# A change to a kernel

A Trainium2 kernel in raw Bass. Each change is traced through the code before it is run; then its result is given, and at the end why.

## The inputs

From the reference program:

~~~python
D_MODEL = 1024
BATCH = 1
SEQ = 512
DEPTH = 1
DEC_BATCH = 8
DEC_SEQ = 8
PAST_LEN = 4096
PAGE_SIZE = 128
EPS = 1e-6
D_FF = ((8 * D_MODEL // 3 + 127) // 128) * 128
GLA_WIDTH = D_MODEL // 2
GLA_HEADS = 4
GLA_DV = GLA_WIDTH // GLA_HEADS
GLA_DK = GLA_DV // 2
GLA_QK_WIDTH = GLA_HEADS * GLA_DK
GLA_GATE_RANK = 16
GLA_TAU = 16.0
GLA_CHUNK = 16
S5_WIDTH = D_MODEL - GLA_WIDTH
S5_P = 16
S5_GROUPS = S5_WIDTH // S5_P
S5_N = 64
S5_DT_MIN = 0.001
S5_DT_MAX = 0.1
MIX_WIDTH = GLA_WIDTH + S5_WIDTH
CROSS_HEADS = 4
CROSS_DH = D_MODEL // CROSS_HEADS
MEM_LEN = 256
IN_SIZES = (GLA_QK_WIDTH, GLA_QK_WIDTH, GLA_WIDTH, GLA_GATE_RANK, GLA_WIDTH, S5_WIDTH)
IN_WIDTH = sum(IN_SIZES)
SPLIT_POINTS = tuple(int(s) for s in np.cumsum(IN_SIZES)[:-1])
kernel_name = "hymba_gla_s5_macaron_decode_step"
~~~

The reference program's inputs, by name, type and shape:

~~~text
x_prompt: float32 [1, 512, 1024]
x_sample: float32 [8, 8, 1024]
state_gla: float32 [1, 8, 4, 64, 128]
state_s5_re: float32 [1, 8, 32, 64]
state_s5_im: float32 [1, 8, 32, 64]
cache_mem_k: float32 [1, 8, 256, 4, 256]
cache_mem_v: float32 [1, 8, 256, 4, 256]
mem_prompt: float32 [1, 256, 1024]
g_ffn1: float32 [1, 1024]
w_ffn1_gu: float32 [1, 1024, 5632]
w_ffn1_down: float32 [1, 2816, 1024]
g_mix: float32 [1, 1024]
w_in: float32 [1, 1024, 2064]
w_gla_gate: float32 [1, 16, 256]
b_gla_gate: float32 [1, 256]
g_gla_out: float32 [1, 128]
s5_lambda_re: float32 [1, 32, 64]
s5_lambda_im: float32 [1, 32, 64]
s5_log_dt: float32 [1, 32]
s5_b_re: float32 [1, 32, 64, 16]
s5_b_im: float32 [1, 32, 64, 16]
s5_c_re: float32 [1, 32, 16, 64]
s5_c_im: float32 [1, 32, 16, 64]
s5_d: float32 [1, 32, 16]
s5_w_glu: float32 [1, 32, 16, 16]
s5_b_glu: float32 [1, 32, 16]
w_out: float32 [1, 1024, 1024]
g_cross: float32 [1, 1024]
g_mem: float32 [1, 1024]
w_cq: float32 [1, 1024, 1024]
w_ckv: float32 [1, 1024, 2048]
w_co: float32 [1, 1024, 1024]
g_ffn2: float32 [1, 1024]
w_ffn2_gu: float32 [1, 1024, 5632]
w_ffn2_down: float32 [1, 2816, 1024]
g_final: float32 [1024]
~~~

## The kernel

This version passes the check below. Parts that the changes do not touch are left out, as marked.

~~~python
import math
from contextlib import ExitStack
import concourse.bass as bass
from concourse import mybir
F32 = mybir.dt.float32
F32R = mybir.dt.float32r
I32 = mybir.dt.int32
ALU = mybir.AluOpType
ACT = mybir.ActivationFunctionType
AX = mybir.AxisListType.X
P = 128
D = 1024
KD = D // P
TP, NB, BT = 512, 8, 8
TS = NB * BT
T = TP + TS
TH = T // 2
NT = (T + P - 1) // P
# ... lines 19 to 24 left out
CH = 64
# ... lines 26 to 32 left out
CD = 256
# ... lines 34 to 39 left out
C_ID, C_SCAN, C_MASK, C_CHUNK, C_BATCH = 0, P, P + T, P + T + 7 * CH, P + T + 7 * CH + C5P
C_END = C_BATCH + NB
G_FFN1, G_MIX, G_CROSS, G_FFN2, G_FINAL, G_MEM = range(6)
def hymba_kernel(nc, A, O, consts):
    with ExitStack() as ctx:
# ... lines 45 to 50 left out
        def S(name):
            if name not in sems:
                sems[name] = ctx.enter_context(nc.semaphore(name))
            return sems[name]
        cst = sb("cst", [P, C_END])
        ident = cst[:, C_ID:C_ID + P]
# ... lines 57 to 60 left out
        mean_d, mean_dv = sb("mean_d", [P, P]), sb("mean_dv", [P, P])
        gains = sb("gains", [P, 6, KD])
        eps = sb("eps", [P, 1])
# ... lines 64 to 66 left out
        xh = sb("xh", [P, KD, T], F32R)
        xl = sb("xl", [P, KD, T], F32R)
# ... lines 69 to 75 left out
        sq = sb("sq", [P, 2, T])
        R = sb("R", [P, T])
        gua = sb("gua", [P, 3, T])
        gs, us, act = (gua[:, i, :] for i in range(3))
        mst = sb("mst", [P, 6])
# ... lines 81 to 95 left out
        def bank(b, *dims, at=0, rows=P):
            n = 1
            for d in dims:
                n *= d
            v = PS[0:rows, :, :].rearrange("p b n -> p (b n)")[:, b * 512 + at:b * 512 + at + n]
            if len(dims) == 1:
                return v
            names = "abcd"[:len(dims)]
            return v.rearrange(f"p ({' '.join(names)}) -> p {' '.join(names)}",
                               **{k: d for k, d in zip(names[1:], dims[1:])})
# ... lines 106 to 141 left out
        x0s = view(AR, 4160, NB, G)
        dd = AR[0:P5, 4416:4416 + G]
        prep = AR[:, 4448:5120]
        WT = view(AR, 5120, G, L5, P5)
        Kt = AR[0:P5, 5120:9216].rearrange("p (g j) -> p g j", g=G)
# ... lines 147 to 152 stand in the diff
        UT = AR[0:C5, 8 * T:8 * T + 4096].rearrange("p (g s q) -> p g s q", g=G, s=L5)
        zin = view(Hs, 0, G, C5P)
        zz = view(Hs, 2048, G, C5P)
        dw_buf = [view(Hs, 8192 + 512 * i, 448) for i in range(2)]
        Y2 = Hs[0:C5, 0:4096].rearrange("p (t j) -> p t j", t=L5)
# ... lines 158 to 161 left out
        sig, sog = view(MM, 1280, T), gs
# ... lines 163 to 165 left out
        KVN = view(MM, 4096, 2, 2 * D)
        mh = view(ARr, 8 * T, KD, M)
        ml = view(ARr, 0, KD, M)
        mnat = view(MM, 2048, 2, D)
        msq = view(MM, 0, D)
# ... lines 171 to 173 left out
        KB = [view(Hs, 2048 * i, 2, D) for i in range(4)]
        KB += [view(Xs, 4096, 2, D), view(Xs, 6144, 2, D), KB[0], KB[1]]
        VB = [KB[2], KB[3], KB[4], KB[5], view(MM, 0, 2, D), view(MM, 2048, 2, D), view(AR, 2048, 2, D), KB[4]]
# ... lines 177 to 184 left out
        PTz = view(AR, 0, 2, H, NB, 4 * BT)
        ROWS = dict(prompt=(1, 2, 4, 5), decode=(3, 6))
        EXPS = dict(prompt=(4, 8, 12, 17), decode=(13, 18))
        TURNS = dict(prompt=(1, 2, 3, 5), decode=(4, 6))
        yy = PR[:, 0:8, :]
# ... lines 190 to 197 stand in the diff
            at = cols
            if len(cols) == 3:
                c0, c1, step = cols
                at = [(i // 2) * step + (c0, c1)[i % 2] for i in range(nblk)]
            groups.append(dict(kind=kind, src=src, n=nblk, K=K, row0=row0, at=at, n0=n0, **kw))
        def ffn(which):
            f0 = 0
            for i, nf in enumerate(FGROUPS):
                add("gu", A[f"w_ffn{which}_gu"], 2 * nf, KD, 0, (f0 * P, F + f0 * P, P), f0=f0 + (which - 1) * FT)
                add("down", A[f"w_ffn{which}_down"], KD, nf, f0 * P, (0, P, 2 * P),
# ... lines 208 to 210 left out
        add("proj", A["w_in"], 8, KD, 0, [D + RANK + (4 + i) * P for i in range(4)] + [i * P for i in range(4)])
        add("proj", A["w_in"], 8, KD, 0, [(4 + i) * P for i in range(4)] + [D + RANK + i * P for i in range(4)])
        add("kv", A["w_ckv"], 16, KD, 0, (0, P, 2 * P))
        add("down", A["w_out"], KD, KD, 0, (0, P, 2 * P), norm=2, half=False)
        add("q", A["w_cq"], KD, KD, 0, (0, P, 2 * P))
        add("down", A["w_co"], KD, KD, 0, (0, P, 2 * P), norm=3, half=False)
        ffn(2)
        W_IN, KV, W_OUT, W_Q, W_O, FFN2 = 6, 8, 9, 10, 11, 12
        blocks = [(g, i) for g in groups for i in range(g["n"])]
# ... lines 220 to 226 stand in the diff
        mm_done = S("mm_done")
        ps_free = S("ps_free")
        sq_ready, acc_ready = S("sq_ready"), S("acc_ready")
        x_hi, x_lo = S("x_hi"), S("x_lo")
        acc_zero = S("acc_zero")
        ss, rt, r_ready = S("ss"), S("rt"), S("r_ready")
        g_scaled, g_act, u_scaled, hid, hid_hi, hid_lo = (S(n) for n in (
            "g_scaled", "g_act", "u_scaled", "hid", "hid_hi", "hid_lo"))
# ... lines 235 to 249 left out
        def _(e):
            def load_x(k):
                e.dma_start(xin[:, 0:4, k * P:(k + 2) * P],
                            A["x_prompt"][0, :, k * P:(k + 2) * P].rearrange("(n p) d -> p n d", p=P)).then_inc(kb_in[k // 2], 16)
            def parameters(i):
                with nc.allow_non_contiguous_dma(reason="16-column rows of w_in, small parameters"):
                    if i == 1:
                        for a in range(2):
                            e.dma_start(nat2[0:G, 0, a * 64:(a + 1) * 64], A["s5_lambda_re"][0]).then_inc(S("d_s5"), 16)
                            e.dma_start(nat2[0:G, 1, a * 64:(a + 1) * 64], A["s5_lambda_im"][0]).then_inc(S("d_s5"), 16)
                        e.dma_start(sm[:, 0, :], A["s5_log_dt"].broadcast_to([P, G])).then_inc(S("d_s5"), 16)
                    if 2 <= i <= 3:
# ... lines 262 to 265 left out
                        e.dma_start(nat[:, :, 64 * a:64 * a + 64],
                                    A[("s5_c_re", "s5_c_im")[a]][0].rearrange("(j g) p n -> (g p) j n", j=4)).then_inc(S("d_s5"), 16)
                    if i == 4:
                        e.dma_start(dd, A["s5_d"][0].rearrange("g p -> p g")).then_inc(S("d_s5"), 16)
                        for a, nm in enumerate(("state_s5_re", "state_s5_im")):
                            part = A[nm][0].rearrange("(j b) g n -> (b g) j n", j=2)
                            e.dma_start(x0n[:, :, 64 * a:64 * a + 64], part).then_inc(S("x0n_in"), 16)
                            e.dma_start(x0sn[:, :, 64 * (1 - a):64 * (1 - a) + 64], part).then_inc(S("x0n_in"), 16)
                    if i == 5:
                        e.dma_start(wzg, A["w_in"][0, :, D:D + RANK].rearrange("(k p) r -> p k r", p=P)).then_inc(S("wzg_in"), 16)
                        e.dma_start(wgate[0:RANK, :], A["w_gla_gate"][0]).then_inc(S("d_gla"), 16)
                        e.dma_start(bgate, A["b_gla_gate"][0].rearrange("(f p) -> p f", p=P)).then_inc(S("d_gla"), 16)
                        e.dma_start(ggla, A["g_gla_out"][0].rearrange("(p a) -> p a", a=1)).then_inc(S("d_gla"), 16)
                        e.dma_start(bglu, A["s5_b_glu"][0].rearrange("(j g) p -> (g p) j", j=4)).then_inc(S("glu_in"), 16)
            def load(n):
                g, i = blocks[n]
                K, col = g["K"], g["at"][i]
                if n >= 4:
                    e.wait_ge(w_lo, n - 1)
# ... lines 285 to 303 stand in the diff
                kv_src = A["cache_mem_k" if n < NB else "cache_mem_v"][0, n % NB]
# ... lines 305 to 310 stand in the diff
                if n % 2:
                    parameters((n - 3) // 2)
                s0 = 2 * (n - groups[W_IN]["n0"] - 5)
                if 0 <= s0 < L5:
                    e.wait_ge(S("tt_zero"), 1)
# ... lines 316 to 318 left out
                if n == groups[KV]["n0"] + 5:
                    e.wait_ge(mm_done, groups[KV]["n0"] + 2)
                    for f in range(2):
                        e.dma_start(S0[:, f, :, :], A["state_gla"][0, :, 2 * f:2 * f + 2].rearrange("b q d e -> (q d) b e")).then_inc(S("s0_in"), 16)
# ... lines 323 to 346 left out
            for n in range(groups[W_O]["n0"] + 4, len(blocks)):
                load(n)
# ... lines 349 to 353 left out
            e.wait_ge(y_out, 16 * NT)
        @block.gpsimd
        def _(e):
            e.memset(mean_d[:], 1.0 / D).then_inc(s_const, 1)
            e.memset(mean_dv[:], 1.0 / DV).then_inc(s_const, 1)
            e.memset(eps[:], EPS).then_inc(s_const, 1)
# ... lines 360 to 374 stand in the diff
            def own(ins):
                mark(ins, "pool_own")
            def mul(o, a, b):
                own(TTT(o, a, b, ALU.mult))
            def poly(o, x, coeffs):
                own(TSC(o, x, coeffs[0], coeffs[1], ALU.mult, ALU.add))
                for c in coeffs[2:]:
                    mul(o, o, x)
                    own(TSC(o, o, c, None, ALU.add))
            def exp(o, x, k, pw):
                own(TSC(x, x, 88.0, -87.0, ALU.min, ALU.max))
                own(TSC(k, x, 1.4426950408889634, ROUND, ALU.mult, ALU.add))
                own(TSC(k, k, -ROUND, None, ALU.add))
                for part in (LN2_HI, LN2_LO):
                    own(TSC(pw, k, -part, None, ALU.mult))
                    own(TTT(x, x, pw, ALU.add))
                poly(o, x, [1.0 / math.factorial(i) for i in range(8, -1, -1)])
                own(TSC(k, k, 127.0, 8388608.0, ALU.add, ALU.mult))
# ... lines 393 to 405 left out
            def s5_parameters():
                dt, dr, th, mag, r8, sn, cs, lr, li, t0, t1, t2, fr, fi = (sm[:, i, :] for i in range(14))
                e.wait_ge(S("prep_in"), 9)
# ... lines 409 to 476 left out
                own(TTT(s1[0:64], s1[0:64], t8[0:64], ALU.subtract))
                own(TTT(s1[64:128], s1[64:128], t8[64:128], ALU.add))
                def double():
# ... lines 480 to 483 left out
                    own(TSC(t2, t2, -0.5, 1.5, ALU.mult, ALU.add))
# ... lines 485 to 490 left out
                for w in (1, 2, 4, 8, 16, 32):
                    times(tc[:, :, w:2 * w], sg[:, :, w:2 * w], tc[:, :, 0:w], sg[:, :, 0:w], wide(cs, w), wide(sn, w),
                          view(AR, 0, G, w), view(AR, 2048, G, w))
                    if w < 32:
# ... lines 495 to 501 stand in the diff
            e.memset(TT, 0.0).then_inc(S("tt_zero"), 1)
            e.wait_ge(ps_free, groups[W_IN]["n0"] + 8)
            mark(TSC(PR[:, 4:6, :], PR[:, 4:6, :], DK ** -0.5, None, ALU.mult), "q_ok")
            e.wait_ge(S("cst_in"), 48)
# ... lines 506 to 519 left out
            sums(2)
            e.wait_ge(mm_done, groups[W_Q]["n0"] + 2)
            own(e.memset(qz, 0.0))
            e.wait_ge(ps_free, groups[W_O]["n0"] + 2)
# ... lines 524 to 528 left out
            e.memset(PTz, 0.0).then_inc(S("ptz_zero"), 1)
            sums(3)
            sums(4)
        @block.tensor
        def _(e):
# ... lines 534 to 542 stand in the diff
                    if ready:
# ... lines 544 to 550 stand in the diff
                        inside[0]()
                    if each:
                        each(i)
                last.then_inc(mm_done, 1)
# ... lines 555 to 597 stand in the diff
                    last = e.transpose(bank(5, P, at=j * P), nat[:, j, :], ident)
                last.then_inc(S("c_mm"), 1)
                e.wait_ge(S("x0n_in"), 64)
                for j in range(2):
                    e.transpose(bank(6, P, at=j * P), x0n[:, j, :], ident)
                    last = e.transpose(bank(6, P, at=256 + j * P), x0sn[:, j, :], ident)
                last.then_inc(S("x0_mm"), 1)
            def s5_matrices():
                e.wait_ge(S("wt_ok"), 1)
                e.wait_ge(S("ca_ok"), 1)
                for r in range(8):
# ... lines 609 to 611 left out
                    for j in range(4):
                        last = e.transpose(bank(4 + r % 2, P, at=j * P), WT[:, 4 * r + j, :, :].rearrange("p s q -> p (s q)"), ident)
                    last.then_inc(S("win_mm"), 1)
                    for j in range(4):
                        g = 4 * r + j
                        last = mm(bank(6 + r % 2, P, at=j * P, rows=P5), Bb[:, g, :],
# ... lines 618 to 642 left out
            def turn_u(s):
                if s == 0:
                    e.wait_ge(ps_free, groups[W_IN]["n0"] + 6)
# ... lines 646 to 694 left out
            def turn_z(s):
                if s == 0:
# ... lines 697 to 700 left out
                    e.transpose(bank(6, P, at=2 * P, rows=G), sm[:, 14, :], ident).then_inc(S("s1_mm"), 1)
# ... lines 702 to 706 left out
            def turn_v(j):
                if j == 0:
                    e.wait_ge(ps_free, groups[W_IN + 1]["n0"] + 6)
# ... lines 710 to 720 left out
            def glu(f):
                if f == 0:
# ... lines 723 to 725 left out
                    e.wait_ge(S("vtok_ok"), NT)
# ... lines 727 to 764 left out
            for b in range(16):
                dense(n0 + b, b % 2, KD, xh, xl, ready=(x_lo, 8) if b == 0 else None,
                      inside=(lambda: rms(1), KD - 3) if b == 0 else None, each=lambda i: beside(b, i))
            def heads(f):
                return ((2 * f, 0), (2 * f + 1, DK))
            def level(r):
                if r == 0:
                    e.wait_ge(S("q_ok"), 1)
                    e.wait_ge(S("memx_lo"), KD)
                    e.wait_ge(ps_free, groups[KV]["n0"] + 2)
# ... lines 775 to 812 left out
            def chunk_states(f):
                e.wait_ge(S("ktok_ok"), NT)
# ... lines 815 to 905 left out
            def mix_half(b, half):
                n = n0 + b
                e.wait_ge(w_lo, n + 3)
                e.wait_ge(ps_free, n + 1)
# ... lines 910 to 935 left out
            e.wait_ge(ps_free, n0 + 3)
            for i in range(2, groups[W_Q]["n"]):
                dense(n0 + i, i % 2, KD, xh, xl, each=turn_kv if i == 2 else None)
            def prompt_scores(j):
                if j:
                    e.wait_ge(S("exp_ok"), EXPS["prompt"][j - 1])
                else:
                    e.wait_ge(ps_free, groups[W_O]["n0"] + 2)
# ... lines 944 to 965 left out
            def turn_keys(b):
                e.wait_ge(kb_in[b % 4], 16 * (b // 4 + 2))
# ... lines 968 to 993 left out
            def decode_values(c):
                e.wait_ge(S("pt_ok"), TURNS["decode"][c])
                for b in range(4 * c, 4 * c + 4):
                    e.wait_ge(kb_in[b % 4], 16 * (b // 4 + 4))
# ... lines 998 to 1047 left out
            def turn_out(j, k0, k1):
                w = min(P, T - j * P)
                for k in range(k0, k1):
                    e.wait_ge(S("yy_ok"), k + 1)
                    last = e.transpose(bank(YB[j], P, at=k * P, rows=w), yy[:, k, j * P:j * P + w], ident)
                return last
            e.wait_ge(ss, 4)
            e.wait_ge(r_ready, 4)
            turn_out(0, 0, KD - 1)
# ... lines 1057 to 1063 stand in the diff
            for j in range(3):
                turn_out(j, KD - 1, KD).then_inc(S("y_tr"), 1)
            for j in range(3, NT):
                e.wait_ge(S("yo_d" if j == 3 else "yo_a"), 1)
                turn_out(j, 0, KD).then_inc(S("y_tr"), 1)
        @block.scalar
        def _(e):
            mark = Mark(e)
            def conv(n):
                if n >= len(blocks):
                    return
                K = blocks[n][0]["K"]
                e.wait_ge(raw_in[n % 4], 16 * (n // 4 + 1))
                e.wait_ge(mm_done, n + 1)
                e.activation(wh[:, n % 2, 0:K * P], raw[:, n % 4, 0:K * P], ACT.Copy).then_inc(w_hi, 1)
            def group(gi, body, hook=None):
                g = groups[gi]
                for i in range(g["n"]):
# ... lines 1082 to 1094 stand in the diff
                e.activation(sq[:, par, :], chunk(h, k), ACT.Square).then_inc(sq_ready, 1)
                if m == 4:
                    e.activation(chunk(yy, k), chunk(h, k), ACT.Copy,
                                 scale=gains[:, G_FINAL, bass.ds(k, 1)]).then_inc(S("yy_ok"), 1)
            def rms(m):
                e.wait_ge(ss, m + 1)
                mark(e.activation(R[:], bank(4, T), ACT.Ln, bias=eps[:]), "act_own")
                e.activation(R[:], R[:], ACT.Exp, scale=-0.5).then_inc(rt, 1)
            def ffn(gi, m):
                for i in range(len(FGROUPS)):
                    g, d = groups[gi + 2 * i], groups[gi + 2 * i + 1]
                    def hidden(i, n, par, g=g):
                        if par == 0:
                            e.wait_ge(g_scaled, i + (g["f0"] + 1))
                            e.activation(act[:], gs[:], ACT.Silu).then_inc(g_act, 1)
                        else:
                            e.wait_ge(hid, i + (g["f0"] + 1))
                            e.activation(chunk(yh, i), us[:], ACT.Copy).then_inc(hid_hi, 1)
                    def down(i, n, par, d=d):
# ... lines 1114 to 1138 stand in the diff
                e.activation(Win[:, 4 * r:4 * r + 4, :], bank(4 + r % 2, 4, P), ACT.Copy).then_inc(S("win_ok"), 1)
            def cross(r):
                n = min(G, 7 * r + 7) - 7 * r
                e.wait_ge(S("d_mm"), r + 1)
                if r >= 2:
                    e.wait_ge(S("d_ok"), r - 1)
                d, dw = bank(4 + r % 4, n, C5), dw_buf[r % 2][:, 0:n * C5P].rearrange("p (g c) -> p g c", g=n)
                for a in (0, 64):
                    e.activation(dw[64 - a:128 - a], d[a:a + 64, :, 0:C5P], ACT.Copy).then_inc(S("dw_ok"), 1)
            def swap(half):
                gg = slice(16 * half, 16 * half + 16)
                e.wait_ge(S("scan_ok"), 1)
                e.activation(zin[0:64, gg, :], zz[64:128, gg, :], ACT.Copy).then_inc(S("swap_a"), 1)
# ... lines 1152 to 1156 left out
            def beside(b):
                if b == 4:
                    e.wait_ge(S("tt_in"), 16 * L5)
                    for s in range(0, L5, 2):
                        e.wait_ge(S("ut_mm"), s + 1)
                        e.activation(UT[:, :, s, :], bank(4 + s % 4, G, P5, rows=C5), ACT.Copy).then_inc(S("ut_ok"), 1)
                elif b == 5:
                    for r in (1, 3):
                        e.wait_ge(S("u2_mm"), r + 1)
                        e.activation(u2[:, 7 * r:7 * r + 7, :], bank(4 + r, 7, C5), ACT.Copy).then_inc(S("u2_a"), 1)
# ... lines 1167 to 1172 left out
                elif b == 8:
                    with nc.allow_non_contiguous_dma(reason="16 columns a row"):
                        e.wait_ge(S("tt_zero"), 2)
                        for gi in range(8):
                            e.dma_start(wglu[16 * gi:16 * gi + 16, :, 16 * gi:16 * gi + 16],
                                        A["s5_w_glu"][0].rearrange("(j g) p q -> g p j q", j=4)[gi]).then_inc(S("glu_in"), 16)
# ... lines 1179 to 1192 left out
                elif b == 12:
                    e.wait_ge(S("y_mm"), 8)
                    e.dma_start(mnat, A["mem_prompt"][0].rearrange("(j p) d -> p j d", p=P)).then_inc(S("mem_in"), 16)
                    for s, tiles, part in ((0, (), ()), (2, (0, 1), ()), (4, (2, 3), (0,)), (6, (4,), (1,))):
                        e.wait_ge(S("zt_mm"), s + 1)
                        e.activation(zT[:, :, s::L5], bank(4, 4, C5), ACT.Copy).then_inc(S("zt_a"), 1)
                        for j in tiles:
                            w = H * DV if j < 4 else 2 * DV
                            e.wait_ge(S("vtok_mm"), j + 1)
                            e.activation(vtok[:, j, 0:w], bank(6 + j % 2, w), ACT.Copy).then_inc(S("vtok_ok"), 1)
# ... lines 1203 to 1205 left out
                    e.activation(mst[:, 2:4], mst[:, 0:2], ACT.Sqrt, bias=eps[:], scale=1.0 / D).then_inc(S("mrt"), 1)
                elif b == 13:
                    for f in range(4):
# ... lines 1209 to 1214 left out
                        e.activation(yh[:, 4 + f, :], sog, ACT.Copy).then_inc(S("mix_hi"), 1)
                elif b == 14:
                    for q in range(KD):
                        e.wait_ge(S("memt_mm"), q + 1)
                        e.activation(mh[:, q, :], bank(4 + q % 2, M), ACT.Copy, scale=gains[:, G_MEM, q:q + 1]).then_inc(S("memx_hi"), 1)
# ... lines 1220 to 1225 left out
            def gated(i):
                if i == 0:
                    e.wait_ge(S("sp_ok"), 1)
                    e.activation(zb, zt, ACT.Exp, scale=1.0 / TAU).then_inc(S("a_ok"), 1)
# ... lines 1230 to 1232 left out
                elif i == 7:
                    for j in range(NT):
                        w = 2 * P if j < 4 else P
                        e.wait_ge(S("ktok_mm"), j + 1)
                        e.activation(ktok[:, j, 0:w], bank(6 + j % 2, w), ACT.Copy).then_inc(S("ktok_ok"), 1)
                elif i == 8:
                    e.wait_ge(S("ktok_ok"), NT)
# ... lines 1240 to 1242 left out
                elif i == 11:
                    for m, B in enumerate((4, 0, 2, 1, 3)):
                        part = slice(4 * B, min(4 * B + 4, 18))
                        e.wait_ge(S("o_mm"), m + 1)
                        e.activation(osq[:, part, :], bank(1 if B == 4 else 4 + B, part.stop - part.start, DV), ACT.Square).then_inc(S("osq_ok"), 1)
                elif i == 12:
                    e.wait_ge(S("oms_ok"), 1)
                    mark(e.activation(oroot, oms, ACT.Ln, bias=eps[:]), "act_own")
                    e.activation(oroot, oroot, ACT.Exp, scale=-0.5).then_inc(S("ort"), 1)
                elif i in (14, 15):
                    for m in range(2 * i - 28, 2 * i - 26):
                        hd = (0, 2, 1, 3)[m]
                        e.wait_ge(S("og_ok"), m + 2)
                        e.activation(yh[:, hd, :], og[:, hd, :], ACT.Copy).then_inc(S("mix_hi"), 1)
            n0 = groups[KV]["n0"]
            e.wait_ge(ps_free, n0 + 2)
            for i in range(16):
                conv(n0 + i + 2)
                e.activation(KVT[:, i, :], bank(2 * (i % 2), M), ACT.Copy).then_inc(ps_free, 1)
                gated(i)
            def norm2(i, n, par):
# ... lines 1264 to 1271 left out
                e.wait_ge(ps_free, n + 3)
                norm_in(2, i, par)
            group(W_OUT, norm2)
            def keep_memory(i, n, par):
                if n == groups[W_Q]["n0"] + 3:
                    e.wait_ge(S("nat_ok"), 8)
                    for j in range(2):
                        for a, nm in enumerate(("mem_k", "mem_v")):
                            e.dma_start(O[nm][0, 0, j * P:(j + 1) * P].rearrange("m h d -> m (h d)"),
                                        KVN[:, j, a * D:(a + 1) * D]).then_inc(kv_out, 16)
            group(W_Q, keep_memory, hook=lambda: rms(2))
            def softmax(r):
# ... lines 1284 to 1286 left out
                for hd in range(H):
                    e.activation(pp[:, hd, :], bank(0, H, M)[:, hd, :], ACT.Exp, bias=att[:, 4 + hd:5 + hd],
                                 scale=CD ** -0.5, accum_out=att[:, 8 + hd:9 + hd]).then_inc(S("exp_ok"), 1)
            def softmax_decode(c):
                e.wait_ge(S("mx_ok"), ROWS["decode"][c])
                e.activation(ppd[:, c, :], bank(7, M, at=c * M), ACT.Exp, bias=attd[:, 4 + c:5 + c],
                             scale=CD ** -0.5, accum_out=attd[:, 8 + c:9 + c]).then_inc(S("exp_ok"), 1)
            def keep_keys(b):
                if b >= 2:
                    e.wait_ge(S("ssm_mm"), b - 1)
                for hd in (0, 2):
                    q = 4 * b + hd
                    e.wait_ge(S("kbt_mm"), q + 1)
                    e.activation(KBT[b % 2][hd].rearrange("p f m -> p (f m)"), bank(4 + q % 3, 512), ACT.Copy).then_inc(S("kbt_a"), 1)
            def values_high(f):
# ... lines 1302 to 1304 left out
                e.activation(yh[:, f, 0:TP], bank(4 + f % 2, TP), ACT.Copy).then_inc(S("pv_hi"), 1)
# ... lines 1306 to 1322 left out
            def decode_high(c):
                e.wait_ge(S("ost_mm"), c + 1)
                e.activation(yh[:, :, TP + 32 * c:TP + 32 * c + 32].rearrange("p (h f) t -> p f h t", f=2),
                             bank(2 + c, 2, H, 32), ACT.Copy).then_inc(S("pvs_hi"), 1)
# ... lines 1327 to 1330 left out
            def norm3(i, n, par):
                e.wait_ge(ps_free, n + 3)
# ... lines 1333 to 1336 left out
            e.wait_ge(ss, 5)
            mark(e.activation(yst[:, 0, :], bank(2, NT), ACT.Ln, bias=eps[:]), "act_own")
            e.activation(yst[:, 0, :], yst[:, 0, :], ACT.Exp, scale=-0.5).then_inc(rt, 1)
            for j in (1, 3):
                e.wait_ge(S("yst_ok"), 1)
                e.wait_ge(S("y_tr"), j + 1)
                e.activation(yo[:, j, :], bank(YB[j], D), ACT.Copy, scale=yst[:, 0, j:j + 1]).then_inc(S("yo_a"), 1)
# ... lines 1344 to 1346 left out
        def _(e):
            mark = Mark(e)
            TTT, TSC, STT, CP = e.tensor_tensor, e.tensor_scalar, e.scalar_tensor_tensor, e.tensor_copy
            def own(ins):
                mark(ins, "dve_own")
            def conv(n):
                if n >= len(blocks):
                    return
                K = blocks[n][0]["K"]
                e.wait_ge(w_hi, n + 1)
                TTT(wl[:, n % 2, 0:K * P], raw[:, n % 4, 0:K * P], wh[:, n % 2, 0:K * P].bitcast(F32), ALU.subtract).then_inc(w_lo, 1)
            def group(gi, body, hook=None, after=None):
                g = groups[gi]
                for i in range(g["n"]):
                    n = g["n0"] + i
                    if hook and i == 0:
                        if not gi:
                            conv(2)
                        hook()
                        if gi:
# ... lines 1367 to 1373 stand in the diff
            def halves(b):
                return PS[:, b:b + 2, 0:TH]
            def two(ap):
                return ap.rearrange("p (a t) -> p a t", a=2)
            def norm_in(m, i, par):
                k = i * 2 + par
                if m < 4:
                    e.wait_ge(x_hi, i * 2 + (8 * m + par + 1))
                    STT(chunk(xl, k), chunk(h, k), gains[:, gain_of[m], bass.ds(k, 1)], chunk(xh, k).bitcast(F32),
                        ALU.mult, ALU.subtract).then_inc(x_lo, 1)
            def inverse(root, square, tmp, name):
                own(e.reciprocal(root, root))
                newton(root, square, tmp, name)
            def newton(root, square, tmp, name):
                own(STT(tmp, root, -0.5, root, ALU.mult, ALU.mult))
# ... lines 1389 to 1394 stand in the diff
                def body(i, n, par):
                    k = i * 2 + par
                    hk = chunk(h, k)
                    STT(two(hk), halves(2 * par), 0.5 if g["half"] else 1.0, two(hk), ALU.mult, ALU.add).then_inc(ps_free, 1)
                return body
            def normed(g):
                def after(i, n, par):
                    e.wait_ge(ps_free, n + 3)
                    norm_in(g["norm"], i, par)
                return after if g["norm"] is not None else None
            def down_group(gi, hook=None):
                group(gi, down(groups[gi]), hook=hook, after=normed(groups[gi]))
            def ffn(gi, m):
                for i in range(len(FGROUPS)):
# ... lines 1409 to 1415 stand in the diff
                            TTT(two(us[:]), halves(2), two(R[:]), ALU.mult).then_inc(ps_free, 1)
                            e.wait_ge(ps_free, n + 3)
                            e.wait_ge(g_act, i + (g["f0"] + 1))
                            TTT(us[:], us[:], act[:], ALU.mult).then_inc(hid, 1)
                    def hidden_low(i, n, par, g=g):
                        if par:
                            e.wait_ge(hid, i + (g["f0"] + 1))
                            e.wait_ge(hid_hi, i + (g["f0"] + 1))
                            TTT(chunk(yl, i), us[:], chunk(yh, i).bitcast(F32), ALU.subtract).then_inc(hid_lo, 1)
                    group(gi + 2 * i, hidden, hook=(lambda: rms(m)) if i == 0 else None, after=hidden_low)
                    if gi == 0 and i == 0:
                        s5_turned()
                    down_group(gi + 2 * i + 1)
            def s5_turned():
                e.wait_ge(S("lam_mm"), 2)
                mark(CP(sm[:, 7:9, :], bank(4, 2, G)), "prep_in")
                own(TTT(sm[:, 12:14, :], sm[:, 7:9, :], sm[:, 7:9, :], ALU.mult))
                own(TTT(sm[:, 14, :], sm[:, 12, :], sm[:, 13, :], ALU.add))
                mark(e.reciprocal(sm[:, 14, :], sm[:, 14, :]), "prep_in")
                e.wait_ge(S("c_mm"), 1)
                cc = bank(5, G, P5)
                mark(CP(cU[0:64], cc[0:64]), "prep_in")
                mark(TSC(cU[64:128], cc[64:128], -1.0, None, ALU.mult), "prep_in")
                mark(TSC(cV[0:64], cc[64:128], -1.0, None, ALU.mult), "prep_in")
                mark(TSC(cV[64:128], cc[0:64], -1.0, None, ALU.mult), "prep_in")
# ... lines 1441 to 1464 stand in the diff
                mark(CP(Kt[:, 4 * r:4 * r + 4, :], bank(6 + r % 2, 4, P, rows=P5)), "kt_ok")
            own(TTT(ktmp, ident[0:P5, None, 0:P5].broadcast_to([P5, G, P5]), dd[:, :, None].broadcast_to([P5, G, P5]), ALU.mult))
            mark(TTT(Kt[:, :, 0:P5], Kt[:, :, 0:P5], ktmp, ALU.add), "ktd_ok")
            e.wait_ge(S("wzg_in"), 16)
            mark(TTT(wzg, wzg, gains[:, G_MIX, :][:, :, None].broadcast_to([P, KD, RANK]), ALU.mult), "wzg_ok")
            def proj(f0, scales):
                def body(i, n, par):
                    f = i * 2 + (f0 + par)
                    TTT(two(chunk(PR, f)), halves(2 * par), two(R[:]), ALU.mult).then_inc(ps_free, 1)
# ... lines 1474 to 1493 left out
            def beside(b):
                if b == 3:
                    e.wait_ge(S("cst_in"), 48)
                    e.wait_ge(S("zg_mm"), 1)
                    mark(TTT(two(zg[0:RANK, :]), PS[0:RANK, 6:8, 0:TH], two(R[0:RANK, :]), ALU.mult), "zg_ok")
                elif b == 4:
                    e.wait_ge(S("tt_in"), 16 * L5)
                    for s in range(1, L5, 2):
                        e.wait_ge(S("ut_mm"), s + 1)
                        CP(UT[:, :, s, :], bank(4 + s % 4, G, P5, rows=C5)).then_inc(S("ut_v"), 1)
# ... lines 1504 to 1547 left out
                elif b == 14:
                    for k in range(KD):
                        e.wait_ge(S("memx_hi"), k + 1)
                        STT(ml[:, k, :], bank(4 + k % 2, M), gains[:, G_MEM, k:k + 1], mh[:, k, :].bitcast(F32),
                            ALU.mult, ALU.subtract).then_inc(S("memx_lo"), 1)
# ... lines 1553 to 1579 left out
            for b in range(16):
# ... lines 1581 to 1585 left out
                TTT(two(PR[:, b, :]), halves(2 * (b % 2)), two(R[:]), ALU.mult).then_inc(ps_free, 1)
# ... lines 1587 to 1614 left out
            def split_mix(m):
                hd = (0, 2, 1, 3)[m]
                e.wait_ge(S("mix_hi"), 5 + m)
                TTT(yl[:, hd, :], og[:, hd, :], yh[:, hd, :].bitcast(F32), ALU.subtract).then_inc(S("mix_ok"), 1)
            def gated_outputs(hh):
                if hh == 0:
                    e.wait_ge(S("rs_ok"), H)
                    e.wait_ge(S("ot_mm"), 1)
                    STT(og[:, :, TP:T], bank(3, H, TS), ggla[:, 0:1], PR[:, 12:16, TP:T], ALU.mult, ALU.mult).then_inc(S("og_ok"), 1)
                for m in (2 * hh, 2 * hh + 1):
                    hd = (0, 2, 1, 3)[m]
                    e.wait_ge(S("ot_mm"), m + 2)
                    STT(og[:, hd, 0:TP], bank(4 + m, TP), ggla[:, 0:1], PR[:, 12 + hd, 0:TP], ALU.mult, ALU.mult).then_inc(S("og_ok"), 1)
# ... lines 1628 to 1659 left out
            def sample_states(k):
                e.wait_ge(S("kvs_mm"), 1)
                f, b0 = k // 2, (k % 2) * 4
# ... lines 1663 to 1666 left out
            for i in range(KD):
                n = n0 + i
                e.wait_ge(mm_done, n + 3)
                if i == 0:
                    e.wait_ge(ps_free, n + 2)
                STT(two(h[:, i, :]), halves(2 * (n % 2)), 1.0, two(h[:, i, :]), ALU.mult, ALU.add).then_inc(ps_free, 1)
# ... lines 1673 to 1675 left out
                e.wait_ge(ps_free, n + 3)
                norm_in(2, i // 2, i % 2)
            def proj(f0):
                def body(i, n, par):
                    f = i * 2 + (f0 + par)
                    TTT(two(chunk(PR, f)), halves(2 * par), two(R[:]), ALU.mult).then_inc(ps_free, 1)
# ... lines 1682 to 1716 left out
            def keep_keys(b):
                if b >= 2:
                    e.wait_ge(S("ssm_mm"), b - 1)
                for hd in (1, 3):
                    q = 4 * b + hd
                    e.wait_ge(S("kbt_mm"), q + 1)
                    CP(KBT[b % 2][hd].rearrange("p f m -> p (f m)"), bank(4 + q % 3, 512)).then_inc(S("kbt_v"), 1)
# ... lines 1724 to 1798 left out
def kernel(**inputs):
# ... lines 1800 to 1804 left out
    arrays, A, O = {}, {}, {}
    for name in _INS:
        a = _np.ascontiguousarray(inputs[name])
        arrays[f"in_{name}"] = a
        A[name] = nc.dram_tensor(f"in_{name}", a.shape, _mybir.dt.from_np(a.dtype), kind="ExternalInput").ap()
    c = constants()
    arrays["in_constants"] = c
    consts = nc.dram_tensor("in_constants", c.shape, _mybir.dt.float32, kind="ExternalInput").ap()
    for name, shape in _OUTS:
        O[name] = nc.dram_tensor(f"out_{name}", shape, _mybir.dt.float32, kind="ExternalOutput").ap()
# ... lines 1815 to 1817 left out
~~~

## The check

Each version is built for the chip and then run in the instruction-level simulator with its race detector on. The run must end, and the outputs must be finite and agree with the reference within bounds. A version can fail by a data race, a semaphore race, a deadlock, NaN or inf, wrong values, a read of memory that it has not written, or a refusal by the build. The simulator fills memory that was never written with NaN and refuses most reads of bytes that still belong to an earlier tile. The race detector takes semaphore waits and drains, with what follows from them, as order. Queue order serves between TensorE's matmuls and transposes, except in the row-tile case below; on another engine it does not order a compute instruction's write after an earlier compute instruction's read, whatever the distance. It also counts as data races, when nothing orders them, two engines on one PSUM bank and 32-partition quadrant, reads included; two matmuls from different row tiles of one tiling mode into one bank and quadrant; and two Pool instructions in which different Q7 cores both read or both write the same 16 partitions, the cores being counted from each operand's start partition. A wait on an engine's compute instruction covers its earlier compute instructions. Most reads of SBUF or PSUM bytes last written under another tensor's name are refused, padding included.

## Change 1, to the kernel above

~~~diff
--- before.py
+++ after.py
@@ -147,6 +147,7 @@
         ktmp = AR[0:P5, 0:G * P5].rearrange("p (g q) -> p g q", g=G)
         nat = view(MM, 5120, 4, P)
         nat2 = view(MM, 5632, 4, P)
+        gnat = nat2[0:6 * KD, 2, :]
         x0n = view(MM, 6144, 2, P)
         x0sn = view(MM, 6400, 2, P)
         u2 = view(AR, 0, G, C5)
@@ -190,8 +191,9 @@
         YB = (4, 6, 0, 4, 6)
         yo = view(MM, 0, NT, D)
         yst = view(MM, NT * D, 3, NT)
+        xsq = gua.rearrange("p i t -> p (i t)")[:, 0:D]
+        xdiag = sq[:, 0, :]
         xin = view(MM, 0, NT, D)
-        gnat = us[0:6 * KD, 0:P]
         groups = []
         def add(kind, src, nblk, K, row0, cols, **kw):
             n0 = sum(g["n"] for g in groups)
@@ -220,7 +222,8 @@
         gain_of = {0: G_FFN1, 1: G_MIX, 2: G_CROSS, 3: G_FFN2, 4: G_FINAL}
         s_load, s_const = S("s_load"), S("s_const")
         kb_in = [S(f"kb_in{i}") for i in range(4)]
-        s_x, x_ev = S("s_x"), S("x_ev")
+        s_x = S("s_x")
+        x_ev = [S("x_ev_a"), S("x_ev_v")]
         raw_in = [S(f"raw_in{i}") for i in range(4)]
         w_hi = S("w_hi")
         w_lo = S("w_lo")
@@ -285,19 +288,20 @@
                 e.dma_start(raw[:, n % 4, 0:K * P].rearrange("p (k n) -> p k n", k=K),
                             g["src"][0, g["row0"]:g["row0"] + K * P, col:col + P].rearrange("(k p) n -> p k n", p=P)
                             ).then_inc(raw_in[n % 4], 16)
+            e.dma_start(gnat[0:KD, :], A["g_ffn1"][0].rearrange("(k p) -> k p", p=P)).then_inc(S("g_first"), 16)
             e.dma_start(ident, consts[:, C_ID:C_ID + P]).then_inc(S("mem_in"), 16)
             e.dma_start(xin[0:TS, 4, :], A["x_sample"].rearrange("b t d -> (b t) d")).then_inc(s_x, 16)
             load_x(0)
             load(0)
             load_x(2)
             load_x(4)
-            load(1)
             load_x(6)
-            e.dma_start(cst[:, C_SCAN:C_BATCH], consts[:, C_SCAN:C_BATCH]).then_inc(S("cst_in"), 16)
-            for a in (0, TS):
-                e.dma_start(cst[a:a + TS, C_BATCH:C_END], consts[0:TS, C_BATCH:C_END]).then_inc(S("cst_in"), 16)
-            load(2)
-            load(3)
+            for n in range(1, 4):
+                load(n)
+            def load_masks():
+                e.dma_start(cst[:, C_SCAN:C_BATCH], consts[:, C_SCAN:C_BATCH]).then_inc(S("cst_in"), 16)
+                for a in (0, TS):
+                    e.dma_start(cst[a:a + TS, C_BATCH:C_END], consts[0:TS, C_BATCH:C_END]).then_inc(S("cst_in"), 16)
             def load_cache(n):
                 if n >= 4:
                     e.wait_ge(kb_in[n % 4], 16 * (n // 4 + 1))
@@ -305,6 +309,8 @@
                 e.dma_start((KB + VB)[n], kv_src.rearrange("(j p) h d -> p j (h d)", p=P)).then_inc(kb_in[n % 4], 16)
             for n in range(4, groups[W_O]["n0"] + 4):
                 load(n)
+                if n == 20:
+                    load_masks()
                 if n - groups[W_Q]["n0"] in (2, 4, 6, 8):
                     e.wait_ge(mm_done, groups[W_Q]["n0"] + 2)
                     load_cache((n - groups[W_Q]["n0"]) // 2 - 1)
@@ -360,15 +366,15 @@
             e.memset(one[:], 1.0).then_inc(s_const, 1)
             e.memset(acc[:, T:], 0.0).then_inc(s_const, 1)
             def sums(m):
-                if m:
-                    e.wait_ge(ss, m)
-                    e.wait_ge(acc_ready, 8 * m)
+                if m > 1:
+                    e.wait_ge(acc_ready, 8 * (m - 1))
+                e.wait_ge(ss, m)
                 e.memset(acc[:, 0:T], 0.0).then_inc(acc_zero, 1)
-                e.wait_ge(acc_zero, m + 1)
+                e.wait_ge(acc_zero, m)
                 for k in range(KD):
-                    e.wait_ge(sq_ready, 8 * m + k + 1)
-                    if 8 * m + k:
-                        e.wait_ge(acc_ready, 8 * m + k)
+                    e.wait_ge(sq_ready, 8 * (m - 1) + k + 1)
+                    if 8 * (m - 1) + k:
+                        e.wait_ge(acc_ready, 8 * (m - 1) + k)
                     e.tensor_tensor(acc[:, 0:T], acc[:, 0:T], sq[:, k % 2, :], ALU.add).then_inc(acc_ready, 1)
             mark = Mark(e)
             TTT, TSC = e.tensor_tensor, e.tensor_scalar
@@ -495,7 +501,6 @@
                         double()
                 own(TSC(sg[64:128], sg[64:128], -1.0, None, ALU.mult))
                 e.sem_inc(S("tables_ok"), 1)
-            sums(0)
             s5_parameters()
             sums(1)
             e.wait_ge(mm_done, groups[W_IN]["n0"] + 2)
@@ -534,9 +539,11 @@
             mark = Mark(e)
             def mm(out, lhsT, rhs, start=True, stop=True, **kw):
                 return e.matmul(out, lhsT, rhs, start=start, stop=stop, **kw)
-            def dense(n, par, K, xa, xb, width=TH, parts=2, ready=None, inside=None, each=None):
+            def dense(n, par, K, xa, xb, width=TH, parts=2, ready=None, inside=None, each=None, ahead=False):
                 e.wait_ge(w_lo, n + 3)
-                e.wait_ge(ps_free, n + 1)
+                if not ahead:
+                    e.wait_ge(ps_free, n + 1)
+                b0 = 6 if ahead else 2 * par
                 last = None
                 for i in range(K):
                     k = i
@@ -544,7 +551,7 @@
                         e.wait_ge(ready[0], ready[1] + i + 1)
                     for wi, (w, x) in enumerate(((wh, xa), (wh, xb), (wl, xa))):
                         for j in range(parts):
-                            last = mm(bank(2 * par + j, width), w[:, par, k * P:(k + 1) * P],
+                            last = mm(bank(b0 + j, width), w[:, par, k * P:(k + 1) * P],
                                       x[:, k, j * width:(j + 1) * width],
                                       start=(i == 0 and wi == 0), stop=(i == K - 1 and wi == 2))
                     if inside and i == inside[1]:
@@ -555,43 +562,54 @@
             def dense_group(gi, xa, xb, ready=None, in_first=None, **kw):
                 g = groups[gi]
                 first = 0
-                if ready or in_first:
-                    first = 1
-                    if gi == 0:
-                        dense(0, 0, KD, xa, xb, ready=ready, each=turn_next)
-                        dense(1, 1, KD, xa, xb, inside=(in_first, 1))
-                    else:
-                        dense(g["n0"], 0, g["K"], xa, xb, ready=ready, inside=in_first and (in_first, KD - 3), **kw)
-                        dense(g["n0"] + 1, 1, g["K"], xa, xb, **kw)
-                for i in range(2 * first, g["n"]):
+                if gi == 0:
+                    first = 3
+                    dense(0, 0, KD, xa, xb, ready=ready, each=turn_next)
+                    e.wait_ge(x_ev[0], 4)
+                    e.wait_ge(x_ev[1], 4)
+                    dense(1, 1, KD, xa, xb, inside=(row_squares, KD - 2))
+                    dense(2, 0, KD, xa, xb, ahead=True)
+                elif ready or in_first:
+                    first = 2
+                    dense(g["n0"], 0, g["K"], xa, xb, ready=ready, inside=in_first and (in_first, KD - 3), **kw)
+                    dense(g["n0"] + 1, 1, g["K"], xa, xb, **kw)
+                for i in range(first, g["n"]):
                     dense(g["n0"] + i, i % 2, g["K"], xa, xb, **kw)
             def mean_squares(src, mean, b):
                 mm(bank(b, 512), mean[:], src[:, 0:512])
                 return mm(bank(b + 1, T - 512), mean[:], src[:, 512:T])
             def rms(m):
-                e.wait_ge(acc_ready, 8 * (m + 1))
+                e.wait_ge(acc_ready, 8 * m)
                 mean_squares(acc, mean_d, 4).then_inc(ss, 1)
+            def row_squares():
+                for j in range(NT):
+                    w = min(P, T - j * P)
+                    e.wait_ge(S("xdiag_ok"), j + 1)
+                    last = mm(bank(4, w, at=j * P), mean_d[0:w, :], xdiag[0:w, j * P:j * P + w])
+                last.then_inc(ss, 1)
             e.wait_ge(S("mem_in"), 16)
             e.wait_ge(s_const, 5)
-            e.wait_ge(s_load, 6 * 16)
-            e.transpose(bank(1, 6 * KD), gnat, ident[0:6 * KD, 0:6 * KD]).then_inc(S("lam_mm"), 1)
+            e.wait_ge(S("g_first"), 16)
+            e.transpose(bank(1, KD), gnat[0:KD, :], ident[0:KD, 0:KD]).then_inc(S("lam_mm"), 1)
             e.wait_ge(s_x, 16)
             def turn_x(k):
                 e.wait_ge(kb_in[k // 2], 16)
                 if k >= 3:
-                    e.wait_ge(x_ev, k - 2)
+                    e.wait_ge(x_ev[(k - 3) % 2], (k - 3) // 2 + 1)
                 for j in range(NT):
                     w = min(P, T - j * P)
                     last = e.transpose(bank(2 + 2 * (k % 3), w, at=j * P), xin[0:w, j, k * P:(k + 1) * P],
                                        ident[0:w, 0:w])
                 last.then_inc(S("x_tr"), 1)
             def turn_next(i):
-                if i + 3 < KD:
-                    turn_x(i + 3)
-            for k in range(3):
+                if i + 4 < KD:
+                    turn_x(i + 4)
+            for k in range(4):
                 turn_x(k)
             def s5_turn():
                 e.wait_ge(S("d_s5"), 16 * 12)
+                e.wait_ge(s_load, 5 * 16)
+                e.transpose(bank(7, 6 * KD), gnat, ident[0:6 * KD, 0:6 * KD])
                 e.transpose(bank(4, G), nat2[0:G, 0, :], ident[0:G, 0:G])
                 e.transpose(bank(4, G, at=G), nat2[0:G, 1, :], ident[0:G, 0:G]).then_inc(S("lam_mm"), 1)
                 for j in range(4):
@@ -1057,7 +1075,7 @@
             turn_out(1, 0, KD - 1)
             e.wait_ge(ps_free, groups[-1]["n0"] + groups[-1]["n"] + 2)
             turn_out(2, 0, KD - 1)
-            e.wait_ge(acc_ready, 8 * 5)
+            e.wait_ge(acc_ready, 8 * 4)
             for j in range(NT):
                 last = mm(bank(2, 1, at=j), acc[:, j * P:(j + 1) * P], mean_d[:, 0:1])
             last.then_inc(ss, 1)
@@ -1082,13 +1100,18 @@
                     n = g["n0"] + i
                     if hook and i == 0 and gi:
                         hook()
-                    conv(n + 2)
-                    if hook and i == 0 and not gi:
+                    if n != 1:
+                        conv(n + 2)
+                    if n == 0:
                         hook()
+                        conv(3)
                     body(i // 2, n, i % 2)
             def norm_in(m, i, par):
-                e.wait_ge(acc_ready, i * 2 + (8 * m + par - 1))
                 k = i * 2 + par
+                if 8 * (m - 1) + k > 1:
+                    e.wait_ge(acc_ready, 8 * (m - 1) + k - 1)
+                if m == 1 and k == 0:
+                    e.wait_ge(S("prep_in"), 10)
                 if m < 4:
                     e.activation(chunk(xh, k), chunk(h, k), ACT.Copy,
                                  scale=gains[:, gain_of[m], bass.ds(k, 1)]).then_inc(x_hi, 1)
@@ -1114,25 +1137,39 @@
                         if d["norm"] is not None:
                             e.wait_ge(ps_free, n + 3)
                             norm_in(d["norm"], i, par)
-                    group(gi + 2 * i, hidden, hook=(lambda: rms(m)) if i == 0 else None)
+                    group(gi + 2 * i, hidden, hook=(lambda: first_norm(m)) if i == 0 else None)
                     group(gi + 2 * i + 1, down)
-            def nothing(i, n, par):
-                pass
+            def row_squares(j):
+                w = min(P, T - j * P)
+                mark(e.activation(xsq[0:w, :], xin[0:w, j, :], ACT.Square, accum_out=mst[0:w, j:j + 1]), "xsq_ok")
+            def first_norm(m):
+                if m == 0:
+                    for j in (3, 4):
+                        row_squares(j)
+                rms(m)
+            e.wait_ge(s_const, 5)
+            mark(e.activation(mst[:, 5:6], eps[:], ACT.Copy), "act_own")
             for i, name in enumerate(("g_ffn1", "g_mix", "g_cross", "g_ffn2", "g_final", "g_mem")):
+                if i == 0:
+                    continue
                 g = A[name] if name == "g_final" else A[name][0]
                 e.dma_start(gnat[KD * i:KD * i + KD, :], g.rearrange("(k p) -> k p", p=P)).then_inc(s_load, 16)
             e.wait_ge(S("prep_in"), 1)
-            e.wait_ge(s_const, 5)
             for k in range(KD):
-                e.wait_ge(x_ev, k + 1)
-                e.activation(xh[:, k, :], h[:, k, :], ACT.Copy, scale=gains[:, G_FFN1, k:k + 1]).then_inc(x_hi, 1)
-                if k >= 2:
-                    e.wait_ge(acc_ready, k - 1)
-                e.activation(sq[:, k % 2, :], h[:, k, :], ACT.Square).then_inc(sq_ready, 1)
+                xt = bank(2 + 2 * (k % 3), T)
+                e.wait_ge(S("x_tr"), k + 1)
+                e.activation(xh[:, k, :], xt, ACT.Copy, scale=gains[:, G_FFN1, k:k + 1]).then_inc(x_hi, 1)
+                if k % 2 == 0:
+                    e.activation(h[:, k, :], xt, ACT.Copy).then_inc(x_ev[0], 1)
                 if k == 0:
                     conv(0)
-                if k == 5:
+                if k == 6:
                     conv(1)
+            for i in range(4):
+                e.wait_ge(kb_in[i], 16)
+            e.wait_ge(s_x, 16)
+            for j in range(3):
+                row_squares(j)
             ffn(0, 0)
             for r in range(8):
                 e.wait_ge(S("win_mm"), r + 1)
@@ -1367,7 +1404,9 @@
                             conv(n + 2)
                     e.wait_ge(mm_done, n + 3)
                     body(i // 2, n, i % 2)
-                    if not (hook and i == 0):
+                    if n == 0:
+                        conv(3)
+                    elif not (hook and i == 0) and n != 1:
                         conv(n + 2)
                     if after:
                         after(i // 2, n, i % 2)
@@ -1389,6 +1428,11 @@
                 own(STT(tmp, square, EPS, tmp, ALU.add, ALU.mult))
                 mark(STT(root, tmp, 1.5, root, ALU.add, ALU.mult), name)
             def rms(m):
+                if m == 0:
+                    for j in range(NT):
+                        w = min(P, T - j * P)
+                        e.wait_ge(S("xsq_ok"), j + 1)
+                        TSC(xdiag[0:w, j * P:j * P + w], ident[0:w, 0:w], mst[0:w, j:j + 1], None, ALU.mult).then_inc(S("xdiag_ok"), 1)
                 e.wait_ge(rt, m + 1)
                 newton(R[:], bank(4, T), gs[:], "r_ready")
             def down(g):
@@ -1409,7 +1453,7 @@
                     g = groups[gi + 2 * i]
                     def hidden(i, n, par, g=g):
                         if par == 0:
-                            TTT(two(gs[:]), halves(0), two(R[:]), ALU.mult).then_inc(g_scaled, 1)
+                            TTT(two(gs[:]), halves(6 if n == 2 else 0), two(R[:]), ALU.mult).then_inc(g_scaled, 1)
                             e.wait_ge(g_scaled, i + (g["f0"] + 1))
                             e.sem_inc(ps_free, 1)
                         else:
@@ -1441,24 +1485,25 @@
                 e.wait_ge(S("x0_mm"), 1)
                 mark(CP(x0, bank(6, NB, G)), "prep_in")
                 mark(CP(x0s, bank(6, NB, G, at=256)), "prep_in")
+                mark(CP(gains[:, 1:, :].rearrange("p i k -> p (i k)"), bank(7, 5 * KD, at=KD)), "prep_in")
             e.sem_inc(w_lo, 2)
             e.sem_inc(mm_done, 2)
             e.sem_inc(ps_free, 2)
             e.wait_ge(S("lam_mm"), 1)
-            mark(CP(gains[:].rearrange("p i k -> p (i k)"), bank(1, 6 * KD)), "prep_in")
-            def x_low(k):
+            mark(CP(gains[:, G_FFN1, :], bank(1, KD)), "prep_in")
+            for k in range(KD):
+                xt = bank(2 + 2 * (k % 3), T)
+                if k % 2 == 0:
+                    e.wait_ge(x_ev[0], k // 2 + 1)
                 e.wait_ge(x_hi, k + 1)
-                STT(xl[:, k, :], h[:, k, :], gains[:, G_FFN1, k:k + 1], xh[:, k, :].bitcast(F32), ALU.mult, ALU.subtract).then_inc(x_lo, 1)
-            for k in range(KD):
-                e.wait_ge(S("x_tr"), k + 1)
-                mark(CP(h[:, k, :], bank(2 + 2 * (k % 3), T)), "x_ev")
-                if k:
-                    x_low(k - 1)
-                if k == 1:
+                STT(xl[:, k, :], h[:, k, :] if k % 2 == 0 else xt, gains[:, G_FFN1, k:k + 1], xh[:, k, :].bitcast(F32),
+                    ALU.mult, ALU.subtract).then_inc(x_lo, 1)
+                if k % 2:
+                    CP(h[:, k, :], xt).then_inc(x_ev[1], 1)
+                if k == 0:
                     conv(0)
                 if k == 6:
                     conv(1)
-            x_low(KD - 1)
             ffn(0, 0)
             for r in range(8):
                 e.wait_ge(S("kt_mm"), r + 1)
~~~

### Trace

1. The hunks, in order.
 - `gnat` moves from `us` to `nat2[0:48, 2, :]` (MM 5888..6016).
 - `xsq` is the first 1024 columns of `gua`; `xdiag` is `sq[:, 0, :]`.
 - `x_ev` becomes a pair, one semaphore per writer.
 - Sync: `g_first` DMA, reordered loads, constants delayed to n == 20.
 - Pool: `sums(0)` goes; `acc_ready`, `acc_zero` and `sq_ready` shift by one norm.
 - PE: `dense` gains `ahead` (banks 6, 7); `row_squares` in banks 4, 5; `turn_x` one step further ahead; gains transposed into bank 1 (8 columns) and later bank 7 (48).
 - ACT: reads PSUM for xh, copies even h chunks, squares rows of xin, moves conv(3).
 - DVE: odd h chunks, xdiag, `halves(6)` for n == 2, gains in two copies.

2. Gains memory. xin takes MM 0..5120, nat 5120..5632, nat2 5632..6144, x0n from 6144. Slot 2 of nat2 meets none of them, and printed DMAs into nat2 use slots 0 and 1. Rows 0..7 come from sync (`g_first` 16) and rows 8..47 from five ACT DMAs (`s_load` 80). PE waits for `g_first` before the first transpose and for `5 * 16` before the second, so all 48 rows are written. Lines 262-265 are left out; nothing printed shows them using slot 2.

3. Who reads gains early? ACT waits `prep_in` 1 for G_FFN1. G_MIX is first used by ACT in `norm_in(1, ...)`, now behind `prep_in` 10. The marks count: first copy 1, sm 2, reciprocal 3, cU and cV 4..7, x0 and x0s 8 and 9, gains 10. Pool's wait for 9 still covers its own operands. The wait closes it.

4. The x loop's PSUM slots are banks 2/3, 4/5, 6/7. PE's `turn_x(3)` waits `x_ev[0]` 1 (chunk 0), turn 4 waits `x_ev[1]` 1 (chunk 1), turn 7 waits `x_ev[0]` 3 (chunk 4). Even chunks are read from PSUM by ACT only, ending in the `x_ev[0]` copy. For odd chunks ACT reads first, then DVE waits `x_hi` k+1, reads twice and increments `x_ev[1]`. So each increment follows every read of its bank, and ACT and DVE are ordered on a shared bank. The STT has one PSUM input at most; its other tensor is xh in SBUF. Legal.

5. Can this loop deadlock? Turns 0..3 go before dense(0); turn 3 needs only ACT's k = 0. dense(0) step 0 needs `x_lo` 1 and `w_lo` 3: DVE adds 2, then conv(0) after k = 0 with `w_hi` 1, which ACT gives after its own k = 0. Step i needs `x_lo` i+1; chunk 4 is turned after step 0, chunk 7 after step 3. conv(1) stands after k = 6 on both engines, and chunk 6 is turned after step 2. No cycle. Bank 1's gains copy precedes `x_lo` 1 on DVE, so dense(0) does not overwrite it early.

6. dense(1) waits both `x_ev` at 4, so banks 2..7 are free. `row_squares` writes 4 × 128 columns in bank 4 and 64 in bank 5, each matmul inside one bank. The lhsT is `mean_d[0:w, :]` and the rhs a diagonal holding the row's sum of squares: the product is the mean square of each token on all partitions, the quantity rms read before. Several `start` matmuls share bank 4, but columns are disjoint and none accumulates.

7. The wait chain of the row squares. ACT waits all four `kb_in` at 16 and `s_x` 16, so xin is landed; rows 0..2 are squared, conv(2) waits `mm_done` 3 (2 plus dense(0)), then rows 3 and 4. DVE does conv(2) after `w_hi` 3, then xdiag j behind `xsq_ok` j+1. PE in dense(1) at k = 6 waits `xdiag_ok` up to 5. dense(1) needs only `w_lo` 4. ACT's `rms(0)` waits `ss` 1, given there. No cycle: nothing before `ss` 1 needs dense(1) finished.

8. Aliases. xsq overlaps gs and us. DVE's newton writes gs only after `xsq_ok` 5, so ACT's writes are over. xdiag shares sq slot 0; ACT's first sq write at m = 1 follows its wait for `ss` 1, which follows PE's reads. xin: could a parameter DMA overwrite it while ACT still reads? `load(5)` waits `w_lo` 4 and then parameters(1) touch nat2 slots 0, 1 and sm, for which PE's transposes were equally unfinished before. `load(7)` waits `w_lo` 6, which is DVE's conv(3), after xdiag. Closed as far as printed. mst columns 0..4 are written before being read; column 5 takes a scratch copy of eps after `s_const` 5.

9. The `ahead` block. dense(2) waits `w_lo` 5 and uses wh slot 0, converted after `mm_done` 3. It writes 6 and 7 with no `ps_free` wait; the last readers there were chunks 2 and 5, covered by the dense(1) waits. DVE reads `halves(6)` for n == 2 after `mm_done` 5. dense(3) waits `ps_free` 4 for banks 2, 3 (block 1 read), and dense(4) waits 5 for banks 0, 1 (block 0 read at 3). Right banks, right counts.

10. Conversions. ACT: n = 0 does conv(2), hook, conv(3); n = 1 none; n = 2 conv(4). DVE: conv(2), hook, body, conv(3); n = 1 none; n = 2 conv(4). Same order and each once. ACT's conv(3) waits `mm_done` 4, which dense(1) gives after the row squares; DVE's body for n = 0 needs `r_ready` work only, not conv(3). No cycle.

11. Bank 7 in `s5_turn`: after block 2's read? Its call line is left out, but it waits for all 12 `d_s5` DMAs, the last at `load(11)`, which waits `w_lo` 10, that is DVE's conv(7), later than DVE's body for n = 2. Ordered. Reuse of bank 7 by `s5_matrices` waits `wt_ok`, and Pool waits only `prep_in` 9, not 10. However DVE enters its down group after the tenth mark, and the FFN's later `dense` calls wait `ps_free` given there, so PE is past that copy before the matrices, which ACT and DVE serve after `ffn(0, 0)`.

12. Shifted sums. m = 1: `ss` 1, memset, `acc_zero` 1, `acc_ready` 1..8. rms(1) waits 8. m = 2 waits 8 and `ss` 2, so PE's read of acc is done. The final read waits 32 = 8 × 4. ACT's sq writes wait k − 1 for m = 1 and 7 for m = 2, k = 0; slot parity is kept. Counts match.

13. Delayed constants: `load(20)` waits `w_lo` 19, inside the first FFN; W_IN starts at block 68 (44 + 24), where the printed `cst_in` 48 waits stand. `nothing` is removed; no printed line calls it. ident reaches DVE through `lam_mm` 1, behind PE's `mem_in` wait.

14. Weighing: no fault found. The riskiest new access is dense(2) into banks 6, 7 without `ps_free`, closed by the two `e.wait_ge(x_ev[...], 4)` lines before dense(1). What remains is unseen lines (nat2 slot 2, other waiters on the shifted counts). The forecast is a pass.

Verdict before the run: it passes the check (chance of passing: 84 in 100).

### Result

The version passed the check.

## Why change 1 passed

A near version failed with a semaphore race:

~~~text
SemaphoreRace: PE (I-1311) waits for semaphore $100 s_load >= 16, which can be met by SP (I-52) (incremented it to 16) and also by Activation (I-11966) (incremented it to 48): on hardware the wait may pass after either.
~~~

From that version to this one:

~~~diff
--- before.py
+++ after.py
@@ -289,5 +289,5 @@
                             g["src"][0, g["row0"]:g["row0"] + K * P, col:col + P].rearrange("(k p) n -> p k n", p=P)
                             ).then_inc(raw_in[n % 4], 16)
-            e.dma_start(gnat[0:KD, :], A["g_ffn1"][0].rearrange("(k p) -> k p", p=P)).then_inc(s_load, 16)
+            e.dma_start(gnat[0:KD, :], A["g_ffn1"][0].rearrange("(k p) -> k p", p=P)).then_inc(S("g_first"), 16)
             e.dma_start(ident, consts[:, C_ID:C_ID + P]).then_inc(S("mem_in"), 16)
             e.dma_start(xin[0:TS, 4, :], A["x_sample"].rearrange("b t d -> (b t) d")).then_inc(s_x, 16)
@@ -590,5 +590,5 @@
             e.wait_ge(S("mem_in"), 16)
             e.wait_ge(s_const, 5)
-            e.wait_ge(s_load, 16)
+            e.wait_ge(S("g_first"), 16)
             e.transpose(bank(1, KD), gnat[0:KD, :], ident[0:KD, 0:KD]).then_inc(S("lam_mm"), 1)
             e.wait_ge(s_x, 16)
@@ -609,5 +609,5 @@
             def s5_turn():
                 e.wait_ge(S("d_s5"), 16 * 12)
-                e.wait_ge(s_load, 6 * 16)
+                e.wait_ge(s_load, 5 * 16)
                 e.transpose(bank(7, 6 * KD), gnat, ident[0:6 * KD, 0:6 * KD])
                 e.transpose(bank(4, G), nat2[0:G, 0, :], ident[0:G, 0:G])
~~~

The weakest place is the split gains load. Sync now loads rows 0 to 7 of `gnat`, and the ACT queue loads the other five gain vectors. PE transposes `gnat[0:KD, :]` first, before those five need have landed.

The near version counted all six DMAs on `s_load`, and PE waited `e.wait_ge(s_load, 16)`. The message says SP's increment to 16 or an Activation increment (to 48) could meet that wait. The five ACT loads stand behind only `e.wait_ge(s_const, 5)` and the `act_own` wait of the mark before them, so nothing orders them after sync's DMA or after PE's wait. PE could then transpose rows 0 to 7 before they land.

`e.wait_ge(S("g_first"), 16)` removes this: one DMA alone increments `g_first`. The later wait is for `5 * 16` on `s_load`, the full total of the five ACT DMAs, so no subset can meet it. The old kernel was safe with one semaphore because its only printed wait was for the full total, `6 * 16`.

The deciding rule behind the message, for DMAs that share a semaphore: an increment that a wait does not count must be ordered after that wait or after the increments that it counts. The Trainium skill's DMA page agrees, since it warns that two in-flight DMAs sharing a semaphore can fill each other's count. The other new orders hold as printed: both `x_ev` waits at 4 before banks 4 to 7 are reused, and the wait for `prep_in` 10. The chip was not run.

The trace in hindsight. The forecast was right. Step 2 decided it in part: it gave each semaphore its owner and its count, but did not ask why `g_first` must be separate, which is the fault that the near run shows. Steps 3, 4, 9 and 12 recount correctly: ten `prep_in` marks, four increments on each `x_ev`, `ps_free` 4 and 5, and 32 for the last `acc_ready` wait.

Step 10 is false in "needs r_ready work only": `e.wait_ge(mm_done, n + 3)` also stands before the body, 3 for n = 0, which dense(0) gives, so its finding holds. Step 8 closed the `parameters(1)` question partly by what was so before.

Steps 2, 5, 11 and 13 lean on left-out lines (other users of slot 2, `ready`, where `s5_turn` is called, calls of `nothing`). The pass settles these for the simulator.

To carry over. When one of several DMA loads that share a semaphore moves to another queue and gets an earlier wait for part of the count, check that each of the other DMAs is ordered after that wait or after the increment that it counts; if not, give the moved DMA its own semaphore and make the remaining wait the full total of the rest.
